# Transformer layer with FFNs, delta-rule and sparse attention mixing, gated projection

A Trainium2 kernel in Tile, and a series of changes to it. Each change is traced through the code, then its result is given.

The kernel runs one layer over 512 tokens: a feed-forward block, a mixer that joins a gated delta rule with sparse attention, a second feed-forward block and a gated projection. Weights arrive through `wchunk`, which splits each chunk into a high and a low `F32R` part, and `mm3` multiplies the parts on the tensor engine into 512-column PSUM tiles. In the delta rule, `chunk_blocks` visits four chunks of 128 tokens, forms key-key blocks `BT` and key-query blocks `KQs` for eight heads each, and `solve` and `levels` invert the triangular blocks before `chain` uses them. Pools open and close in stack order on the left and right of SBUF, and tiles of one tag share slots. Semaphores generated from the recorded reads and writes of each tile order the engines and DMAs.

## The inputs

The reference program's inputs, by name, type and shape:

~~~text
x: float32 [1, 512, 1024]
p: float32 [1, 1, 512, 256]
ffn1_norm_pre: float32 [1, 1024]
ffn1_norm_post: float32 [1, 1024]
ffn1_w_in: float32 [1, 1024, 5632]
ffn1_w_out: float32 [1, 2816, 1024]
mix_norm_pre: float32 [1, 1024]
mix_norm_post: float32 [1, 1024]
mix_w_in: float32 [1, 1024, 6232]
conv_w: float32 [1, 4, 1536]
a_log: float32 [1, 8]
dt_bias: float32 [1, 8]
dn_norm_g: float32 [1, 64]
idx_k_norm_g: float32 [1, 64]
w_br_a: float32 [1, 512, 1024]
w_br_b: float32 [1, 512, 1024]
mix_w_out: float32 [1, 1024, 1024]
ffn2_norm_pre: float32 [1, 1024]
ffn2_norm_post: float32 [1, 1024]
ffn2_w_in: float32 [1, 1024, 5632]
ffn2_w_out: float32 [1, 2816, 1024]
ple_norm_pre: float32 [1, 1024]
ple_norm_post: float32 [1, 1024]
ple_w_gate: float32 [1, 1024, 1024]
ple_w_proj: float32 [1, 256, 1024]
~~~

## The kernel

This version passes the check below. Parts that the changes do not touch are left out, as marked.

~~~python
from contextlib import ExitStack
import concourse.bass as bass
import concourse.tile as tile
from concourse import mybir
from concourse._compat import with_exitstack
F32 = mybir.dt.float32
F32R = mybir.dt.float32r
AF = mybir.ActivationFunctionType
ALU = mybir.AluOpType
AX = mybir.AxisListType
PSUM = bass.MemoryType.PSUM
DRAM = bass.MemoryType.DRAM
T = 512
D = 1024
KT = 8
FT = 22
EPS = 1e-6
BIG = 1e30
FILL = -3.3e38
TAKEN = -3.4e38
C_ID, C_G, C_TRI, C_CB, C_COS, C_SIN = 0, 128, 136, 264, 392, 424
C_N = 456
P_CONV, P_ALOG, P_DT, P_DN, P_IK = 0, 48, 56, 64, 128
P_N = 192
G_F1, G_MIX, G_F2, G_PLE = 0, 2, 4, 6
@with_exitstack
def layer_kernel(ctx, tc, x, pT, wf1, wo1, wfm, wsm, wtm, wbr, wout, wf2, wo2, wgate, wproj,
                 gains, consts, params, out):
    nc = tc.nc
    V, A, G, PE, SY = nc.vector, nc.scalar, nc.gpsimd, nc.tensor, nc.sync
    cp = ctx.enter_context(tc.tile_pool(name="cp", bufs=1))
    wp = ctx.enter_context(tc.tile_pool(name="wp", bufs=3))
    up = ctx.enter_context(tc.tile_pool(name="up", bufs=1))
    sp = ctx.enter_context(tc.tile_pool(name="sp", bufs=2))
    hp = ctx.enter_context(tc.tile_pool(name="hp", bufs=1))
    dp = ctx.enter_context(tc.tile_pool(name="dp", bufs=1, space=DRAM))
    pp_ = ctx.enter_context(tc.tile_pool(name="psum", bufs=4, space=PSUM))
# ... lines 38 to 40 left out
    def pool(name, side="left"):
        return tc.tile_pool(name=name, bufs=1, reuse_waits="tile", side=side)
    def mmp(name="mm"):
        return pp_.tile([128, 512], F32, name=name, tag="mm")
    def axp(name="ax"):
        return pp_.tile([128, 512], F32, name=name, tag="ax")
    cst = cp.tile([128, C_N], F32, name="cst")
    prm = cp.tile([128, P_N], F32, name="prm")
# ... lines 49 to 53 left out
    ones = cp.tile([128, 128], F32, name="ones")
    V.memset(ones, 1.0)
    mhalf = cp.tile([128, 32], F32, name="mhalf")
    V.memset(mhalf, -0.5)
    def rsqrt(out_, in_, n, inner=None):
        e = mhalf[:, :n]
        if inner:
            e = e.rearrange("p (a b) -> p a b", b=inner)
        G.tensor_tensor(out_, in_, e, op=ALU.pow)
    def gain_row(i):
        return bass.AP(tensor=gains.tensor, offset=gains.offset + i * D, ap=[[0, 128], [1, D]])
    def wchunk(src, n=1024, dst=None, eng=None):
        raw = wp.tile([128, 1024], F32, name="raw", tag="raw", bufs=2)
        SY.dma_start(raw[:, :n], src)
        if dst is None:
            hi = wp.tile([128, 1024], F32R, name="whi", tag="whi", bufs=3)
            lo = wp.tile([128, 1024], F32R, name="wlo", tag="wlo", bufs=3)
        else:
            hi, lo = dst
        A.copy(hi[:, :n], raw[:, :n])
        (eng or V).tensor_sub(lo[:, :n], raw[:, :n], hi[:, :n].bitcast(F32))
        return hi, lo
    def mm3(ps, l, r, start, stop):
        PE.matmul(ps, l[0], r[0], start=start, stop=False)
        PE.matmul(ps, l[0], r[1], start=False, stop=False)
        PE.matmul(ps, l[1], r[0], start=False, stop=stop)
    def cols(pair, a, b):
        return pair[0][:, a:b], pair[1][:, a:b]
    def tr(dst, src, n=128):
        PE.transpose(dst, src, ident[:n, :n])
    SEG = (slice(0, 256), slice(256, 512))
    ALL = slice(0, T)
    def new_u():
        return (up.tile([128, KT, T], F32R, name="uhi"), up.tile([128, KT, T], F32R, name="ulo"))
    def u_at(u, k, n):
        return u[0][:, k, n], u[1][:, k, n]
    def inv_rms(ss, half):
        ms = sp.tile([128, 1], F32, name="ms", bufs=4)
        f = 4.0 if half else 1.0
        V.tensor_scalar(ms, ss, f / D, f * EPS, op0=ALU.mult, op1=ALU.add)
        r = sp.tile([128, 1], F32, name="rinv", bufs=4)
        rsqrt(r, ms, 1)
        return r
    def first_u(tt, h, u, t):
        hs = sp.tile([128, 1], F32, name="hs", bufs=4)
        A.activation(t, h[:, tt, :], AF.Square, accum_out=hs)
        V.tensor_scalar(t, h[:, tt, :], inv_rms(hs, False), None, op0=ALU.mult)
        tk = slice(tt * 128, tt * 128 + 128)
        for j in range(2):
            pt = axp("put")
# ... lines 104 to 106 left out
            for i in range(4):
                k = 4 * j + i
                g = cst[:, C_G + k:C_G + k + 1]
                pv = pt[:, i * 128:(i + 1) * 128]
                A.activation(u[0][:, k, tk], pv, AF.Copy, scale=g)
            for i in range(4):
                k = 4 * j + i
                g = cst[:, C_G + k:C_G + k + 1]
                pv = pt[:, i * 128:(i + 1) * 128]
                V.scalar_tensor_tensor(u[1][:, k, tk], pv, g, u[0][:, k, tk].bitcast(F32),
                                       op0=ALU.mult, op1=ALU.subtract)
    def make_u(tt, h, gn, u, t):
        hs = sp.tile([128, 1], F32, name="hs", bufs=4)
        A.activation(t, h[:, tt, :], AF.Square, accum_out=hs)
        r = inv_rms(hs, False)
        V.scalar_tensor_tensor(t, h[:, tt, :], r, gn, op0=ALU.mult, op1=ALU.mult)
        tk = slice(tt * 128, tt * 128 + 128)
        for j in range(2):
            pt = axp("put")
# ... lines 126 to 129 left out
            ks = slice(4 * j, 4 * j + 4)
            A.copy(u[0][:, ks, tk], pv)
            V.tensor_sub(u[1][:, ks, tk], pv, u[0][:, ks, tk].bitcast(F32))
    def out_proj(nj, load, lhs, order1, order2, held, half, ys, gp, finish, free, evac=None, lead=0, held0=0, split=False):
        sums = [sp.tile([128, 3], F32, name=f"sums{tt}", bufs=1) for tt in range(4)]
        junk = env.small.tile([128, T], F32, name="junk")
        def part(ps, tt, w, j, start, stop, lo=0, hi=512):
            tk = slice(tt * 128, tt * 128 + 128)
            for i in range(2):
                mm3(ps[:, lo:hi], lhs(2 * j + i, tk), cols(w, i * 512 + lo, i * 512 + hi), start and i == 0, stop and i == 1)
        def done(tt, ch, ps, n, lo=0, hi=512):
            c = slice(ch * 512 + lo, ch * 512 + hi)
            src = ps[:, lo:hi]
            if evac is not None:
                src = evac(tt, c, src)
            A.activation(junk[:, lo:hi], src, AF.Square, accum_out=sums[tt][:, n:n + 1])
            V.tensor_tensor(ys[tt][:, c], src, gp[:, c], op=ALU.mult)
        def close(tt, n):
            ss = sp.tile([128, 1], F32, name="ss", bufs=4)
            if n == 2:
                V.tensor_tensor(ss, sums[tt][:, 0:1], sums[tt][:, 1:2], op=ALU.add)
            else:
                V.tensor_reduce(ss, sums[tt], axis=AX.X, op=ALU.add)
            finish(tt, inv_rms(ss, half))
        for ch, order in ((0, order1), (1, order2)):
# ... lines 155 to 158 left out
            for tt in range(4):
                for a, j in enumerate(order[:n0]):
                    part(ps[tt], tt, ws[a], j, a == 0, a == nj - 1)
            for a, j in enumerate(order[:n]):
                if a < n0:
                    continue
                w = load(ch, j, None)
                for tt in range(4):
                    part(ps[tt], tt, w, j, a == 0, a == nj - 1)
            ws = [load(ch, j, a if ch else None) for a, j in enumerate(order[n:])]
            for tt in range(4):
                cut = ((0, 256), (256, 512)) if split and ch and tt == 3 else ((0, 512),)
                for i, (lo, hi) in enumerate(cut):
                    if i:
                        ps[tt] = axp("acc2")
                    for a, j in enumerate(order[n:]):
                        part(ps[tt], tt, ws[a], j, n + a == 0, n + a == nj - 1, lo, hi)
                    if ch and tt == 3 and hi == 512:
# ... lines 177 to 180 left out
    def start_tiles(tiles, u):
        for si, n in enumerate(SEG):
            for i, (w, r, ev) in enumerate(tiles):
                ps = (mmp if si == 0 else axp)("p0")
                for k in range(KT):
                    mm3(ps[:r, n], cols(w, k * r, (k + 1) * r), u_at(u, k, n), k == 0, k == KT - 1)
                ev(n, ps)
    def sandwich_tail(h, ys, gn, u):
        def finish(tt, r):
            V.scalar_tensor_tensor(h[:, tt, :], ys[tt], r, h[:, tt, :], op0=ALU.mult, op1=ALU.add)
            make_u(tt, h, gn, u, ys[tt])
        return finish
    def start_weights(fp, wf, n, slots):
        for i in range(n):
            dst = None
            if i >= slots:
                c = 14 + 2 * (i - slots)
                dst = (fp.tile([128, 1024], F32R, name=f"xh{i}", tag=f"hid{c}"),
                       fp.tile([128, 1024], F32R, name=f"xl{i}", tag=f"hid{c + 1}"))
            yield wchunk(wf[i], dst=dst, eng=G if wf is wf2 and i > 1 else None)
    def ffn(fp, free, wf, wo, h, u, gi, gn_i, first):
        hid = [None] * FT
        marks = []
        g = {}
        def ev(f, part):
            def run(n, ps):
                if part == 0:
                    if f == 2 and len(first) == 6:
                        t = g[f] = fp.tile([128, T], F32, name="gt", tag="gt")
                    else:
                        t = g[f] = sp.tile([128, T], F32, name="gt", tag="t512", bufs=2)
# ... lines 212 to 220 left out
        def hid_tile(f):
            return fp.tile([128, 2, T], F32R, name=f"hid{f}")
        nf = len(first) // 2
        for f in range(nf):
            hid[f] = hid_tile(f)
        start_tiles([(w, 128, ev(i // 2, i % 2)) for i, w in enumerate(first)], u)
        for f in range(nf, FT):
            hid[f] = hid_tile(f)
# ... lines 229 to 234 left out
        gp = env.small.tile([128, D], F32, name="gp")
        gn = env.small.tile([128, D], F32, name="gn")
# ... lines 237 to 239 left out
        ys = [env.small.tile([128, D], F32, name=f"ys{tt}") for tt in range(4)]
        u2 = new_u()
        def load(ch, j, a):
            dst = None
            if a is not None:
                dst = [fp.tile([128, 1024], F32R, name=f"xo{a}{i}", tag=f"hid{14 + 2 * a + i}") for i in range(2)]
            return wchunk(wo[ch, j], dst=dst)
        order2 = list(range(7, 11)) + list(range(0, 7))
        out_proj(11, load, lambda f, tk: (hid[f][:, 0, tk], hid[f][:, 1, tk]), list(range(11)), order2, 4, True,
                 ys, gp, sandwich_tail(h, ys, gn, u2), free)
        return u2
    hdram = dp.tile([128, 4, D], F32, name="hdram")
    gd = dp.tile([16, 128, T], F32, name="gd")
    ybd = dp.tile([128, KT, T], F32, name="ybd")
    dgd = dp.tile([4, 32, 32, 32], F32, name="dgd")
    zd = dp.tile([4, 32, 32, 32], F32, name="zd")
    rowd = dp.tile([2, 4, 8, 128], F32, name="rowd")
    h = hp.tile([128, 4, D], F32, name="h", tag="hz")
    with pool("s1", "right") as small:
# ... lines 259 to 261 left out
        xt = [small.tile([128, D], F32, name=f"ys{i}") for i in range(2)]
# ... lines 263 to 265 left out
        gn = small.tile([128, D], F32, name="gn")
# ... lines 267 to 284 left out
    mx_pool, mix_pool, tail_pool = ExitStack(), ExitStack(), ExitStack()
    mx = mx_pool.enter_context(pool("mx"))
    mp = mix_pool.enter_context(pool("mixp"))
    sm = mp.tile([128, 4, 88], F32, name="sm")
    def fm_mm(ps, w):
        for k in range(KT):
            mm3(ps, cols(w, k * 128, (k + 1) * 128), u_at(u, k, ALL), k == 0, k == KT - 1)
    def conv_mm(j):
# ... lines 293 to 295 left out
        y = sp.tile([128, T], F32, name="cy", tag="t512", bufs=2)
# ... lines 297 to 301 left out
        if j < 8:
            dst = (qT, kT)[j // 4][:, j % 4, :]
        else:
            dst = mx.tile([128, T], F32, name="vfm", tag="gst", bufs=3)
        A.activation(dst, y, AF.Silu)
        return dst
    def conv_tr(j, dst):
        pr = j % 4
        pt = axp("pct")
        for c in range(4):
            tr(pt[:, c * 128:c * 128 + 128], dst[:, c * 128:c * 128 + 128])
        pt = pt.rearrange("p (c h d) -> p c h d", h=2, d=64)
        hs = slice(2 * pr, 2 * pr + 2)
        def by_head(a):
            return a[:, :, hs][:, :, :, None].to_broadcast([128, 4, 2, 64])
        def tok(a):
            return a[:, :, pr * 128:pr * 128 + 128].rearrange("p c (h d) -> p c h d", d=64)
        if j < 8:
            sq = mx.tile([128, T], F32, name="sq", tag="grl", bufs=2).rearrange("p (c h d) -> p c h d", h=2, d=64)
# ... lines 321 to 326 left out
    def gate_ev(j):
        t = mx.tile([128, T], F32, name="gst", bufs=3)
        def run(n, ps):
            A.activation(t[:, n], ps[:, n], AF.Tanh, scale=0.5)
            if n.stop == T:
                SY.dma_start(gd[j], t)
        return run
    def gate_tile(j, after=None):
        w = wchunk(wfm[12 + j])
        pg = mmp("pg")
        for k in range(KT):
            with (tc.issue_after(after.ins) if after is not None and k >= 4 else ExitStack()):
                mm3(pg, cols(w, k * 128, (k + 1) * 128), u_at(u, k, ALL), k == 0, k == KT - 1)
        gate_ev(j)(ALL, pg)
    def gate_load(j):
        t = mx.tile([128, T], F32, name="grl", bufs=2)
        SY.dma_start(t, gd[j])
        return t
    def tm_mm(ps, tt, w):
        for k in range(KT):
            c = (k % 4) * 256
            mm3(ps, u_at(u, k, slice(tt * 128, tt * 128 + 128)), cols(w[k // 4], c, c + 256), k == 0, k == KT - 1)
    def tm_group(g, evac, after=None):
        for ch in range(2):
            w = [wchunk(wtm[4 * g + 2 * ch + i]) for i in range(2)]
            for tt in range(4):
                ps = mmp("ptm")
                tm_mm(ps[:, :256], tt, w)
                evac(tt, slice(ch * 256, ch * 256 + 256), ps[:, :256])
                if after is not None:
                    after()
    sx = [(mp if t in ("kT", "kd", "qT") else mx).tile([128, 2, 1024], F32R, name=f"sx{t}", tag=t)
          for t in ("kT", "kd", "qT", "oa", "ol")]
    sx = [(t[:, 0], t[:, 1]) for t in sx]
    smT = sp.tile([128, T], F32, name="smT", tag="t512", bufs=2)
    xqi = mp.tile([128, 4, T], F32, name="xqi", tag="vbt")
    with tc.high_priority(200):
        w_q = [wchunk(wtm[0]), wchunk(wtm[1])]
        w_g = {8: wchunk(wfm[20])}
        w_q += [wchunk(wtm[2], dst=sx[0]), wchunk(wtm[3], dst=sx[1])]
        w_s = wchunk(wsm, 704, dst=sx[2])
        for i in (9, 10):
            w_g[i] = wchunk(wfm[12 + i], dst=sx[i - 6])
    gev = {j: gate_ev(j) for j in w_g}
    for si, n in enumerate(SEG):
        psum = (mmp if si == 0 else axp)
        def gate(j):
            ps = psum("p0")
            for k in range(KT):
                mm3(ps[:, n], cols(w_g[j], k * 128, (k + 1) * 128), u_at(u, k, n), k == 0, k == KT - 1)
            gev[j](n, ps)
        def small_tile():
            ps = psum("p0")
            for k in range(KT):
                mm3(ps[:88, n], cols(w_s, k * 88, (k + 1) * 88), u_at(u, k, n), k == 0, k == KT - 1)
            A.copy(smT[:88, n], ps[:88, n])
        if si == 1:
            small_tile()
        pq = [psum("p0"), psum("p0")]
        for ch in range(2):
            for i in range(2):
                tm_mm(pq[i][:, ch * 256:ch * 256 + 256], 2 * si + i, w_q[2 * ch:2 * ch + 2])
            if si == 0 and ch == 0:
                gate(8)
        for i in range(2):
            A.activation(xqi[:, 2 * si + i], pq[i], AF.Copy, scale=0.125)
        if si == 0:
            small_tile()
        else:
            gate(8)
        gate(9)
        gate(10)
    att_pool, dsa_pool, gdn_pool = ExitStack(), ExitStack(), ExitStack()
    tp = att_pool.enter_context(pool("att", "right"))
    ap = dsa_pool.enter_context(pool("dsa"))
    qT = mp.tile([128, 4, T], F32, name="qT", tag="qT")
    pst = axp("psmt")
    for tt in range(4):
        tr(pst[:, tt * 88:(tt + 1) * 88], smT[:88, tt * 128:(tt + 1) * 128], 88)
    A.copy(sm, pst[:, 0:352].rearrange("p (t c) -> p t c", c=88))
    def rope(x, hd):
        xv = x.rearrange("p t (h d) -> p t h d", d=64)
        a, b = xv[:, :, :, 0:8], xv[:, :, :, 8:16]
        cb = cos[:, :, None, :].to_broadcast([128, 4, hd, 8])
        sb = sin[:, :, None, :].to_broadcast([128, 4, hd, 8])
        t = [ap.tile([128, 4, hd, 8], F32, name=f"rp{i}", tag=f"rp{i}_{hd}", bufs=1) for i in range(4)]
        V.tensor_tensor(t[0], a, cb, op=ALU.mult)
        V.tensor_tensor(t[1], b, sb, op=ALU.mult)
        V.tensor_tensor(t[2], b, cb, op=ALU.mult)
        V.tensor_tensor(t[3], a, sb, op=ALU.mult)
        V.tensor_tensor(a, t[0], t[1], op=ALU.subtract)
        V.tensor_tensor(b, t[2], t[3], op=ALU.add)
    hz = hp.tile([128, 2, 4, T], F32, name="hz")
    qbT, kbT = hz[:, 0], hz[:, 1]
    ki = ap.tile([128, 4, 128], F32, name="ki")
    kiT = [ap.tile([128, T], F32R, name=f"kiT{i}") for i in range(2)]
    wq = ap.tile([128, 4, 8], F32, name="wq")
    V.tensor_scalar(wq, sm[:, :, 80:88], 8.0 ** -0.5, None, op0=ALU.mult)
    ks = sm[:, :, 16:80]
    ksq = ap.tile([128, 4, 64], F32, name="ksq", bufs=1)
    A.activation(ksq, ks, AF.Square)
    kss = sp.tile([128, 4], F32, name="kss", bufs=1)
    V.tensor_reduce(kss, ksq, axis=AX.X, op=ALU.add)
    V.tensor_scalar(kss, kss, 1.0 / 64, EPS, op0=ALU.mult, op1=ALU.add)
    rki = sp.tile([128, 4], F32, name="rki", bufs=1)
# ... lines 432 to 436 left out
    G.tensor_copy(ki[:, :, 64:128], ki[:, :, 0:64])
    def tm_to_fm(src, dst):
        for pr in range(4):
            pt = axp("ptr")
            for tt in range(4):
                tr(pt[:, tt * 128:(tt + 1) * 128], src[:, tt, pr * 128:(pr + 1) * 128])
            A.copy(dst[:, pr, :], pt)
    def group_rope(g, f, tag, dst, after=None):
        x = ap.tile([128, 4, T], F32, name=f"tm{g}", tag=tag)
        tm_group(g, lambda tt, c, ps: A.activation(x[:, tt, c], ps, AF.Copy, scale=f), after)
        rope(x, 8)
        tm_to_fm(x, dst)
    qiT = [mp.tile([128, 4, T], F32R, name=f"qi{i}", tag=t) for i, t in enumerate(("kT", "kd"))]
    qiT = [qiT[hd // 4][:, hd % 4, :] for hd in range(8)]
# ... lines 451 to 466 left out
    for tt in (3, 2, 1):
        S = 128 * (tt + 1)
        sc = tp.tile([128, S], F32, name=f"sc{tt}")
        for hd in range(8):
            pd = axp("pd")
            for i in range(2):
                PE.matmul(pd[:, :S], qiT[hd][:, tt * 128:(tt + 1) * 128], kiT[i][:, :S], start=i == 0, stop=i == 1)
            rl = tp.tile([128, T], F32, name="rl", tag="at", bufs=3)
            A.activation(rl[:, :S], pd[:, :S], AF.Relu)
# ... lines 476 to 485 left out
    def drip(n):
        for _ in range(min(n, len(rounds))):
            tt, r = rounds.pop(0)
            sc = works[tt]
            m8 = sp.tile([128, 8], F32, name="m8", bufs=3)
            V.max(m8, sc)
            V.match_replace(sc, m8, sc, TAKEN)
            if r == 15:
                V.tensor_scalar(sc, sc, TAKEN, BIG, op0=ALU.not_equal, op1=ALU.mult)
    def g32(name):
        return mp.tile([128, 4, 8], F32, name=name)
    def bc64(ap_):
        return ap_[:, :, None].to_broadcast([128, 8, 64])
    def v64(ap_):
        return ap_.rearrange("p (h d) -> p h d", d=64)
# ... lines 501 to 514 left out
    eal = mp.tile([128, 8], F32, name="eal")
# ... lines 516 to 521 left out
    pgc = axp("pgc")
    PE.matmul(pgc[:, 0:32], tri, g_.rearrange("p a b -> p (a b)"), start=True, stop=True)
    PE.matmul(pgc[:, 32:64], ones, g_.rearrange("p a b -> p (a b)"), start=True, stop=True)
    gcs = mp.tile([128, 3, 4, 8], F32, name="gcs")
    A.copy(gcs[:, 0], pgc[:, 0:32].rearrange("p (a b) -> p a b", b=8))
    A.copy(gcs[:, 1], pgc[:, 32:64].rearrange("p (a b) -> p a b", b=8))
    V.tensor_tensor(gcs[:, 2], gcs[:, 1], gcs[:, 0], op=ALU.subtract)
    ex = mp.tile([128, 3, 4, 8], F32, name="ex")
# ... lines 530 to 532 left out
    group_rope(1, -0.125, "tmC", qbT, lambda: drip(1))
    group_rope(2, 1.0, "tmA", kbT, lambda: drip(1))
    vb = tp.tile([128, 4, T], F32, name="vb")
    tm_group(3, lambda tt, c, ps: A.activation(vb[:, tt, c], ps, AF.Copy), lambda: drip(1))
    dsa_pool.close()
    for j in (11, 12):
        gate_tile(j)
        drip(4)
    kT = mp.tile([128, 4, T], F32, name="kT")
    kd = mp.tile([128, 4, T], F32, name="kd")
    ssq, ssk, rq, rk, s8, s82, rkb, sbt = [g32(n) for n in ("ssq", "ssk", "rq", "rk", "s8", "s82", "rkb", "sbt")]
    rows = mp.tile([128, 2, 4, 8], F32, name="rows")
    vbt = mp.tile([128, 4, T], F32, name="vbt")
    gp = gdn_pool.enter_context(pool("gdn"))
    BT = gp.tile([128, 32, 128], F32, name="BT")
    KQs = gp.tile([128, 32, 128], F32, name="KQs")
    def chunk_blocks():
        for c in range(4):
            tk = slice(c * 128, c * 128 + 128)
            us = slice(8 * c, 8 * c + 8)
            kbr = mx.tile([128, 4, 128], F32, name="kbr", tag="grl", bufs=2)
            for hh in range(2):
                SY.dma_start(kbr[64 * hh:64 * hh + 64], rowd[1, c, hh::2][None].to_broadcast([64, 4, 128]))
            V.tensor_tensor(kbr, kT[:, :, tk], kbr, op=ALU.mult)
            for h4 in range(2):
                DT = tp.tile([128, 4, 128], F32, name="DT", tag="at", bufs=3)
                SY.dma_start(DT, rowd[0, c, 4 * h4:4 * h4 + 4][None].to_broadcast([128, 4, 128]))
                G.affine_select(DT, DT, pattern=[[0, 4], [1, 128]], compare_op=ALU.is_ge, fill=-BIG,
                                base=0, channel_multiplier=-1)
                V.tensor_tensor(DT, DT, gcs[:, 0, c, 4 * h4:4 * h4 + 4][:, :, None].to_broadcast([128, 4, 128]),
                                op=ALU.subtract)
                A.activation(DT, DT, AF.Exp)
                pA = [mmp("pA") for _ in range(2)]
                for i2 in range(2):
                    pr = 2 * h4 + i2
                    for hh in range(2):
                        hb = slice(64 * hh, 64 * hh + 64)
                        PE.matmul(pA[hh][:, i2 * 128:i2 * 128 + 128], kT[hb, pr, tk], kbr[hb, pr, :],
                                  start=True, stop=True)
                        PE.matmul(pA[hh][:, 256 + i2 * 128:384 + i2 * 128], kT[hb, pr, tk], qT[hb, pr, tk],
                                  start=True, stop=True)
                for hh in range(2):
                    u0 = 8 * c + 4 * h4 + hh
                    d2 = DT[:, hh::2, :]
                    for dst, o in ((BT, 0), (KQs, 256)):
                        V.tensor_tensor(dst[:, u0:u0 + 3:2, :], pA[hh][:, o:o + 256].rearrange("p (a b) -> p a b", b=128),
                                        d2, op=ALU.mult)
                yield
            for b in range(4):
                bs = slice(32 * b, 32 * b + 32)
                SY.dma_start(dgd[b, us].rearrange("u j i -> j u i"), BT[bs, us, bs])
    blocks = chunk_blocks()
    ztmp = gp.tile([128, 256], F32, name="ztmp")
    late = []
    for j in list(range(4, 8)) + list(range(4)) + list(range(8, 12)):
        drip(1)
        late.append((j, conv_mm(j)))
        if j != 4:
            conv_tr(*late.pop(0))
        if j == 0:
            V.tensor_scalar(ssk, ssk, EPS, None, op0=ALU.add)
            rsqrt(rk, ssk, 32, 8)
        if j == 2:
            tc.keep_in_program_order(V.tensor_tensor(rkb, rk, beta, op=ALU.mult))
            V.tensor_copy(rows[:, 0], gcs[:, 0])
            V.tensor_tensor(rows[:, 1], rkb, rk, op=ALU.mult)
            V.scalar_tensor_tensor(sbt, rows[:, 1], -1.0, ex[:, 0], op0=ALU.mult, op1=ALU.mult)
            prow = axp("prow")
            tr(prow[:64, 0:128], rows.rearrange("p s a b -> p (s a b)"))
            rowT = mp.tile([128, 128], F32, name="rowT")
# ... lines 603 to 616 left out
    obt = mx.tile([128, 4, T], F32, name="obt", tag="oa")
    units = [(tt, 2 * p + i) for p in range(4) for tt in (3, 0, 2, 1) for i in range(2)]
    ats, pts, pos, rss = {}, {}, {}, {}
    def att_soft(i):
        tt, hd = units[i]
        S = 128 * (tt + 1)
        b, pr = 64 * (hd % 2), hd // 2
        pa = axp("pat")
        PE.matmul(pa[:, :S], qbT[b:b + 64, pr, tt * 128:tt * 128 + 128], kbT[b:b + 64, pr, :S],
                  start=True, stop=True)
        at = tp.tile([128, T], F32, name="at", bufs=3)
        nm = sp.tile([128, 1], F32, name="nm", bufs=4)
        V.tensor_tensor_reduce(at[:, :S], pa[:, :S], bias[tt], 1.0, BIG, ALU.add, ALU.min, nm)
        sm1 = sp.tile([128, 1], F32, name="sm1", bufs=4)
        A.activation(at[:, :S], at[:, :S], AF.Exp, bias=nm, scale=-1.0, accum_out=sm1)
        rs = sp.tile([128, 1], F32, name="rs", bufs=6)
# ... lines 633 to 635 left out
    def att_tr(i):
        tt, hd = units[i]
        S = 128 * (tt + 1)
        at = ats.pop(i)
        ppt = axp("ppt")
        for s_ in range(tt + 1):
            tr(ppt[:, s_ * 128:(s_ + 1) * 128], at[:, s_ * 128:(s_ + 1) * 128])
        pt = tp.tile([128, T], F32, name="pt", bufs=2)
        (A.copy if hd % 4 else V.tensor_copy)(pt[:, :S], ppt[:, :S])
        pts[i] = pt
    def att_pv(i):
        tt, hd = units[i]
        if hd % 2 == 0:
            pos[0] = mmp("pob")
        po, pt = pos[0], pts.pop(i)
        c = slice(64 * (hd % 2), 64 * (hd % 2) + 64)
        for s_ in range(tt + 1):
            PE.matmul(po[:, c], pt[:, s_ * 128:(s_ + 1) * 128], vb[:, s_, hd * 64:(hd + 1) * 64],
                      start=s_ == 0, stop=s_ == tt)
        A.activation(obt[:, tt, hd * 64:hd * 64 + 64], po[:, c], AF.Copy, scale=rss.pop(i))
    def solve():
        dz = mx.tile([128, 2, 32, 32], F32, name="dz", tag="ol")
# ... lines 658 to 668 left out
        ZC, XC, Z = Dg, Zt, BT
# ... lines 670 to 676 left out
    for i in range(len(units) + 3):
# ... lines 678 to 681 left out
        if i == 7:
            for _ in blocks:
                pass
            ZC, XC, Z = solve()
# ... lines 686 to 691 left out
    ob = hp.tile([128, 2, 4, T], F32R, name="ob", tag="hz")
    ob_hi, ob_lo = ob[:, 0], ob[:, 1]
    for tt in range(4):
        tk = slice(tt * 128, tt * 128 + 128)
        pt = axp("pobt")
        for pr in range(4):
            tr(pt[:, pr * 128:pr * 128 + 128], obt[:, tt, pr * 128:pr * 128 + 128])
        pt = pt.rearrange("p (a b) -> p a b", b=128)
        A.activation(ob_hi[:, :, tk], pt, AF.Copy, scale=0.5)
        V.scalar_tensor_tensor(ob_lo[:, :, tk], pt, 0.5, ob_hi[:, :, tk].bitcast(F32), op0=ALU.mult, op1=ALU.subtract)
    att_pool.close()
    gp2 = gdn_pool.enter_context(pool("gdn2", "right"))
    def g2(name, shape=(128, T)):
        return gp2.tile(list(shape), F32, name=name, tag="g2", bufs=7)
    def y_b(m2):
        wb = wchunk(wbr[m2])
        for mi in range(2):
            m = 2 * m2 + mi
            py = mmp("pyb")
            for k in range(4):
                c = mi * 512 + k * 128
                mm3(py, cols(wb, c, c + 128), (ob_hi[:, k, :], ob_lo[:, k, :]), k == 0, k == 3)
            t = gate_load(8 + m)
            y = mx.tile([128, T], F32, name="yb", tag="gst", bufs=3)
            V.scalar_tensor_tensor(y, t, 1.0, py, op0=ALU.add, op1=ALU.mult)
            SY.dma_start(ybd[:, m, :], y)
    oah = mx.tile([128, 4, 4, 128], F32R, name="oah", tag="oa")
    zs = gp2.tile([128, 4, T], F32, name="zs")
    zs = [zs[:, tt] for tt in range(4)]
    Sb = [sp.tile([128, 4, 128], F32, name=f"S{i}", tag="t512", bufs=2) for i in range(2)]
# ... lines 722 to 724 left out
    def levels(c):
        us = slice(8 * c, 8 * c + 8)
        pw = axp("pw")
        for i in range(8):
            u_ = 8 * c + i
            for p0 in (0, 64):
                PE.matmul(pw[p0 + 32:p0 + 64, i * 32:i * 32 + 32], BT[p0:p0 + 32, u_, p0 + 32:p0 + 64],
                          XC[p0:p0 + 32, u_, :], start=True, stop=True, tile_position=(p0, p0 + 32))
        yield
        WN = g2("WN", (128, 2, 8, 32))
        W, NX = WN[:, 0], WN[:, 1]
# ... lines 736 to 738 left out
        for i in range(8):
            u_ = 8 * c + i
            for p0 in (32, 96):
                PE.matmul(pdx[p0:p0 + 32, i * 32:i * 32 + 32], ZC[p0:p0 + 32, u_, :], W[p0:p0 + 32, i, :],
                          start=True, stop=True, tile_position=(p0, p0))
        yield
        XW = g2("XW", (128, 8, 64))
# ... lines 746 to 755 left out
        for i in range(8):
            PE.matmul(pw2[64:128, i * 64:i * 64 + 64], BT[0:64, 8 * c + i, 64:128], X11[:, i, :],
                      start=True, stop=True, tile_position=(0, 64))
        yield
        W2 = XW
        A.copy(W2[64:128], pw2[64:128].rearrange("p (a b) -> p a b", b=64))
        pdz = axp("pdz")
        for i in range(8):
            PE.matmul(pdz[0:64, i * 64:i * 64 + 64], W2[64:128, i, :], Z[64:128, 8 * c + i, 64:128],
                      start=True, stop=True, tile_position=(64, 0))
        V.tensor_scalar(Z[0:64, us, 64:128], pdz[0:64].rearrange("p (a b) -> p a b", b=64), -1.0, None, op0=ALU.mult)
    def chain(c):
        tk = slice(c * 128, c * 128 + 128)
        S0, S1 = Sb[c % 2], Sb[(c + 1) % 2]
        KQ = KQs[:, 8 * c:8 * c + 8]
        if c > 0:
            pP = axp("pP")
            for pr in range(4):
                PE.matmul(pP[:, pr * 128:pr * 128 + 128], kT[:, pr, tk], S0[:, pr, :], start=True, stop=True)
            rhs = g2("rhs")
            V.tensor_tensor(v64(rhs), v64(pP), bc64(sbt[:, c, :]), op=ALU.mult)
# ... lines 777 to 781 left out
        for hd in range(8):
            hc = slice(hd * 64, hd * 64 + 64)
            PE.matmul(pvn[:, hc], Z[:, 8 * c + hd, :], rhs[:, hc], start=True, stop=True)
        vn = g2("vn")
        A.copy(vn, pvn)
        if c < 3:
            pS = axp("pS")
            for pr in range(4):
                cc = slice(pr * 128, pr * 128 + 128)
                PE.matmul(pS[:, cc], kd[:, c, cc], vn[:, cc], start=True, stop=True)
            for hh in range(2):
                hb = slice(64 * hh, 64 * hh + 64)
                V.tensor_tensor(S1[hb, :, hb], S0[hb, :, hb],
                                ex[hb, 1, c, hh::2][:, :, None].to_broadcast([64, 4, 64]), op=ALU.mult)
                V.tensor_tensor(S1[hb, :, hb], S1[hb, :, hb],
                                pS.rearrange("p (a b) -> p a b", b=128)[hb, :, hb], op=ALU.add)
        o = g2("o")
        if c > 0:
            pQ = axp("pQ")
            for pr in range(4):
                PE.matmul(pQ[:, pr * 128:pr * 128 + 128], qT[:, pr, tk], S0[:, pr, :], start=True, stop=True)
            V.tensor_tensor(v64(o), v64(pQ), bc64(ex[:, 0, c, :]), op=ALU.mult)
        po = axp("po")
        for hd in range(8):
            hc = slice(hd * 64, hd * 64 + 64)
            PE.matmul(po[:, hc], KQ[:, hd, :], vn[:, hc], start=True, stop=True)
        if c > 0:
            V.tensor_tensor(o, o, po, op=ALU.add)
# ... lines 810 to 815 left out
        fa = sp.tile([128, 8], F32, name="fa", bufs=2)
# ... lines 817 to 821 left out
    def finish_b(c):
        o, fa = os_[c]
        tc.keep_in_program_order(V.tensor_tensor(fa, fa, s8[:, c, :], op=ALU.mult))
        V.tensor_tensor(v64(o), v64(o), bc64(fa), op=ALU.mult)
        V.tensor_tensor(o, o, zs[c], op=ALU.mult)
    def finish_c(c):
        o, _ = os_[c]
        pot = axp("pot")
        for pr in range(4):
            t = PE.transpose(pot[:, pr * 128:pr * 128 + 128], o[:, pr * 128:pr * 128 + 128], ident)
            if pr == 0:
                tc.keep_in_program_order(t)
        marks.append(t)
        pot = pot.rearrange("p (a b) -> p a b", b=128)
        A.activation(oah[:, c], pot, AF.Copy, scale=0.5)
        V.scalar_tensor_tensor(oal[:, c], pot, 0.5, oah[:, c].bitcast(F32), op0=ALU.mult, op1=ALU.subtract)
# ... lines 838 to 846 left out
    oal = mx.tile([128, 4, 4, 128], F32R, name="oal", tag="ol")
# ... lines 848 to 858 left out
    if True:
        tl = tail_pool.enter_context(pool("tail"))
        mgh = tl.tile([128, KT, T], F32R, name="mgh")
        mgl = tl.tile([128, KT, T], F32R, name="mgl")
        gpt = small.tile([128, D], F32, name="gp")
        gnt = small.tile([128, D], F32, name="gn")
        ys = [small.tile([128, D], F32, name=f"ys{tt}") for tt in range(4)]
        h = hp.tile([128, 4, D], F32, name="h2", tag="hz")
        for tt in range(4):
            SY.dma_start(h[:, tt, :], hdram[:, tt, :])
        for m2 in range(4):
            wb = wchunk(wbr[4 + m2])
            for mi in range(2):
# ... lines 872 to 877 left out
                ybm = mx.tile([128, T], F32, name="ybm", tag="gst", bufs=3)
# ... lines 879 to 887 left out
        xo = {0: [tl.tile([128, 1024], F32R, name=f"xo{i}") for i in range(2)],
              1: [tl.tile([128, 1024], F32R, name=f"xp{i}") for i in range(2)],
              2: [tl.tile([128, 1024], F32R, name=f"xq{i}") for i in range(2)]}
        out_proj(4, lambda ch, j, a: wchunk(wout[ch, j], dst=xo.get(a)),
                 lambda k, tk: (mgh[:, k, tk], mgl[:, k, tk]), list(range(4)), list(range(4)), 4, False, ys, gpt,
                 sandwich_tail(h, ys, gnt, u2), lambda: (tail_pool.close(), mx_pool.close()), held0=2)
        u = u2
# ... lines 895 to 899 left out
    def proj_mm(w, psum):
        out_ = []
        for tt in range(4):
            ps = psum("pj")
            tk = slice(tt * 128, tt * 128 + 128)
            for k in range(2):
                mm3(ps, (pt_[0][:, k, tk], pt_[1][:, k, tk]), cols(w, k * 512, k * 512 + 512), k == 0, k == 1)
            out_.append(ps)
        return out_
    pj = [proj_mm(wpj[0], mmp), proj_mm(wpj[1], axp)]
    with pool("pl") as pp:
        wg = [(pp.tile([128, 1024], F32R, name=f"wgh{i}"), pp.tile([128, 1024], F32R, name=f"wgl{i}"))
              for i in range(6)]
        gp = small.tile([128, D], F32, name="gp")
        A.dma_start(gp, gain_row(G_PLE + 1))
        proj = [pp.tile([128, D], F32, name=f"pj{tt}") for tt in range(4)]
        ys = [small.tile([128, D], F32, name=f"ys{tt}") for tt in range(4)]
# ... lines 917 to 919 left out
        def load(ch, j, a):
            return wchunk(wgate[ch, j], dst=wg[j] if ch == 0 else wg[2 + j] if j >= 2 else None)
        def sig_mul(tt, c, ps):
            A.activation(ys[tt][:, c], ps, AF.Tanh, scale=0.5)
            V.scalar_tensor_tensor(proj[tt][:, c], ys[tt][:, c], 1.0, proj[tt][:, c], op0=ALU.add, op1=ALU.mult)
            return proj[tt][:, c]
        def finish(tt, r):
            for c in (slice(0, 512), slice(512, 1024)):
                V.scalar_tensor_tensor(h[:, tt, c], ys[tt][:, c], r, h[:, tt, c], op0=ALU.mult, op1=ALU.add)
                SY.dma_start(out[tt][:, c], h[:, tt, c])
        out_proj(4, load, lambda k, tk: u_at(u, k, tk), list(range(4)), list(range(4)), 4, False, ys, gp, finish,
                 lambda: None, evac=sig_mul, lead=2, split=True)
_G = ["ffn1_norm_pre", "ffn1_norm_post", "mix_norm_pre", "mix_norm_post",
      "ffn2_norm_pre", "ffn2_norm_post", "ple_norm_pre", "ple_norm_post"]
_ARGS = ["x", "pT", "wf1", "wo1", "wfm", "wsm", "wtm", "wbr", "wout", "wf2", "wo2", "wgate", "wproj",
         "gains", "consts", "params"]
def _layout(x, p, ffn1_norm_pre, ffn1_norm_post, ffn1_w_in, ffn1_w_out,
            mix_norm_pre, mix_norm_post, mix_w_in, conv_w, a_log, dt_bias,
            dn_norm_g, idx_k_norm_g, w_br_a, w_br_b, mix_w_out,
            ffn2_norm_pre, ffn2_norm_post, ffn2_w_in, ffn2_w_out,
            ple_norm_pre, ple_norm_post, ple_w_gate, ple_w_proj):
    import numpy as np
    given = dict(locals())
    a = {k: np.asarray(v) for k, v in given.items() if k != "np"}
    def fm(w):
        k, n = w.shape
        return w.reshape(k // 128, 128, n // 128, 128).transpose(2, 1, 0, 3).reshape(n // 128, 128, k)
    def ffn_in(w):
        g, u = fm(w[:, :2816]), fm(w[:, 2816:])
        return np.stack([g, u], axis=1).reshape(44, 128, 1024)
    out = {}
    def tm(w):
        k, n = w.shape
        return w.reshape(k // 256, 2, 128, 2, 512).transpose(3, 0, 2, 1, 4).reshape(2, k // 256, 128, 1024)
    out["x"] = a["x"][0].reshape(4, 128, 1024)
    out["pT"] = a["p"][0, 0].T.reshape(2, 128, 512).transpose(1, 0, 2).reshape(128, 1024)
    for i in (1, 2):
        out[f"wf{i}"] = ffn_in(a[f"ffn{i}_w_in"][0])
        out[f"wo{i}"] = tm(a[f"ffn{i}_w_out"][0])
    w = a["mix_w_in"][0]
    o = np.cumsum([0, 512, 512, 512, 512, 8, 8, 512, 512, 512, 512, 64, 8, 1024, 1024])
    c = [w[:, o[i]:o[i + 1]] for i in range(14)]
    out["wfm"] = fm(np.concatenate([c[0], c[1], c[2], c[12], c[13]], axis=1))
    out["wsm"] = np.concatenate([c[4], c[5], c[10], c[11]], axis=1).reshape(8, 128, 88).transpose(1, 0, 2).reshape(128, 704)
    tg = np.stack([c[9], c[6], c[7], c[8], c[3]])
    out["wtm"] = tg.reshape(5, 2, 4, 128, 2, 256).transpose(0, 4, 1, 3, 2, 5).reshape(20, 128, 1024)
    br = np.stack([fm(a["w_br_b"][0]), fm(a["w_br_a"][0])])
    out["wbr"] = br.reshape(2, 4, 2, 128, 512).transpose(0, 1, 3, 2, 4).reshape(8, 128, 1024)
    out["wout"] = tm(a["mix_w_out"][0])
    out["wgate"] = tm(a["ple_w_gate"][0])
    out["wproj"] = tm(a["ple_w_proj"][0]).reshape(2, 128, 1024)
    pr = np.zeros((128, P_N), np.float32)
    out["gains"] = np.stack([a[n][0] for n in _G])
    pr[:, P_CONV:P_CONV + 48] = a["conv_w"][0].reshape(4, 12, 128).transpose(2, 1, 0).reshape(128, 48)
    pr[:, P_ALOG:P_ALOG + 8] = a["a_log"][0]
    pr[:, P_DT:P_DT + 8] = a["dt_bias"][0]
    pr[:, P_DN:P_DN + 64] = a["dn_norm_g"][0]
    pr[:, P_IK:P_IK + 64] = a["idx_k_norm_g"][0]
    out["params"] = pr
    cs = np.zeros((128, C_N), np.float32)
    r = np.arange(128)
    cs[:, C_ID:C_ID + 128] = np.eye(128)
    cs[:, C_G:C_G + 8] = a["ffn1_norm_pre"][0].reshape(8, 128).T
    cs[:, C_TRI:C_TRI + 128] = r[:, None] <= r[None, :]
    cs[:, C_CB:C_CB + 128] = np.where(r[None, :] <= r[:, None], 0.0, BIG)
    inv = (500000.0 ** (-np.arange(0, 16, 2) / 16.0)).astype(np.float32)
    ang = np.arange(512, dtype=np.float32)[:, None] * inv[None, :]
    for at, f in ((C_COS, np.cos), (C_SIN, np.sin)):
        cs[:, at:at + 32] = f(ang.astype(np.float64)).reshape(4, 128, 8).transpose(1, 0, 2).reshape(128, 32)
    out["consts"] = cs
    return {k: np.ascontiguousarray(v, dtype=np.float32) for k, v in out.items()}
def kernel(**inputs):
    import numpy as np
    import concourse.bacc as bacc
    from concourse.bass_utils import run_bass_kernel_spmd
    nc = bacc.Bacc("TRN2", target_bir_lowering=False, num_devices=1)
    arrays = _layout(**inputs)
    args = [nc.dram_tensor(n, arrays[n].shape, F32, kind="ExternalInput").ap() for n in _ARGS]
    args.append(nc.dram_tensor("out", (4, 128, 1024), F32, kind="ExternalOutput").ap())
    with tile.TileContext(nc, schedule_with_timeline_sim=True) as tc:
        layer_kernel(tc, *args)
    r = run_bass_kernel_spmd(nc, [arrays], core_ids=[0])
    return np.asarray(r.results[0]["out"]).reshape(1, 512, 1024)
~~~

## The check

Each version is built for the chip and then run in the instruction-level simulator with its race detector on. The run must end, and the outputs must be finite and agree with the reference within bounds. A version can fail by a data race (a PSUM bank conflict among them), a semaphore race, a deadlock, NaN or inf, wrong values, a read of memory that it has not written, or a refusal by the build. The simulator fills memory that was never written with NaN and refuses most reads of bytes that still belong to an earlier tile. Tile gives a tile its slot at its first write; tiles of one tag take their slots in the order in which the code first writes them, while other ready work may be reordered; a deadlock over slots is found when the kernel is built.

## Change 1, to the kernel above

~~~diff
--- before.py
+++ after.py
@@ -574,9 +574,9 @@
                 for hh in range(2):
                     u0 = 8 * c + 4 * h4 + hh
                     d2 = DT[:, hh::2, :]
-                    for dst, o in ((BT, 0), (KQs, 256)):
-                        V.tensor_tensor(dst[:, u0:u0 + 3:2, :], pA[hh][:, o:o + 256].rearrange("p (a b) -> p a b", b=128),
-                                        d2, op=ALU.mult)
+                    prod = pA[hh].rearrange("p (a w b) -> p w a b", w=2, b=128)
+                    for w, dst in enumerate((BT, KQs)):
+                        V.tensor_tensor(dst[:, u0:u0 + 3:2, :], prod[:, w], d2, op=ALU.mult)
                 yield
             for b in range(4):
                 bs = slice(32 * b, 32 * b + 32)
~~~

The change replaces the two column slices that the `V.tensor_tensor` calls take from `pA[hh]` with one rearranged view, `prod`, indexed by `w` for `BT` and `KQs`. Two things are to be checked: whether `prod[:, w]` has the shape of `d2` and of `dst[:, u0:u0 + 3:2, :]`, and whether its columns are those where the matmuls put the `kbr` and `qT` products respectively.

`pA[hh]` has 512 columns, so splitting them as `(a w b)` with `w=2` and `b=128` gives `a` = 2, and `prod[:, w]` is [128, 2, 128]. `DT[:, hh::2, :]` takes two of four heads, and `u0:u0 + 3:2` takes units `u0` and `u0 + 2`. The shapes agree, so nothing refuses the call.

In `prod`, index (w, a, b) names column a·256 + w·128 + b. The matmuls still write the `kbr` products at 0–127 and 128–255 and the `qT` products at 256–383 and 384–511. `prod[:, 0]` therefore takes 0–127 and 256–383: `BT` unit `u0` is right, but unit `u0 + 2` receives the key-query scores of `i2` = 0.

`kbr` is `kT` times the row factor `rowd[1, c]`, which comes from `rows[:, 1]`, that is `beta` over `ssk`; `qT` enters its matmul without that factor, so its scores keep their raw size. The diagonal 32 by 32 parts of the unscaled blocks are written to `dgd` before `solve()` runs, and the blocks stay in `BT` for `levels`, which multiplies `BT` by `XC`, `ZC` by `W`, `BT` by `X11`, and last `W2` by `Z` into `pdz`. The magnitudes compound through these products until sums in `pdz` leave the fp32 range.

Verdict: it produces NaN or inf.

Result: the version produced NaN or inf.

~~~text
NonfiniteError: pdz_6469 has 7 nonfinite elements, 0.0213623046875%
~~~

## Change 2, to the kernel above

~~~diff
--- before.py
+++ after.py
@@ -399,7 +399,8 @@
     att_pool, dsa_pool, gdn_pool = ExitStack(), ExitStack(), ExitStack()
     tp = att_pool.enter_context(pool("att", "right"))
     ap = dsa_pool.enter_context(pool("dsa"))
-    qT = mp.tile([128, 4, T], F32, name="qT", tag="qT")
+    kq = mp.tile([128, 2, 4, T], F32, name="kq", tag="qT")
+    qT = kq[:, 1]
     pst = axp("psmt")
     for tt in range(4):
         tr(pst[:, tt * 88:(tt + 1) * 88], smT[:88, tt * 128:(tt + 1) * 128], 88)
@@ -567,10 +568,8 @@
                     pr = 2 * h4 + i2
                     for hh in range(2):
                         hb = slice(64 * hh, 64 * hh + 64)
-                        PE.matmul(pA[hh][:, i2 * 128:i2 * 128 + 128], kT[hb, pr, tk], kbr[hb, pr, :],
-                                  start=True, stop=True)
-                        PE.matmul(pA[hh][:, 256 + i2 * 128:384 + i2 * 128], kT[hb, pr, tk], qT[hb, pr, tk],
-                                  start=True, stop=True)
+                        PE.matmul(pA[hh][:, i2 * 256:i2 * 256 + 256].rearrange("p (w b) -> p w b", b=128),
+                                  kT[hb, pr, tk], kq[hb, :, pr, tk], start=True, stop=True)
                 for hh in range(2):
                     u0 = 8 * c + 4 * h4 + hh
                     d2 = DT[:, hh::2, :]
@@ -992,7 +991,7 @@
     import numpy as np
     import concourse.bacc as bacc
     from concourse.bass_utils import run_bass_kernel_spmd
-    nc = bacc.Bacc("TRN2", target_bir_lowering=False, num_devices=1)
+    nc = bacc.Bacc("TRN2", target_bir_lowering=False, num_devices=1, dynamic_dma_scratch_size=1024)
     arrays = _layout(**inputs)
     args = [nc.dram_tensor(n, arrays[n].shape, F32, kind="ExternalInput").ap() for n in _ARGS]
     args.append(nc.dram_tensor("out", (4, 128, 1024), F32, kind="ExternalOutput").ap())
~~~

The change makes `qT` the second half of a double-size tile `kq`, merges each pair of `pA` matmuls into one over `kq[hb, :, pr, tk]`, and sets `dynamic_dma_scratch_size=1024`. Two things are to be checked: whether `kq[:, 0]` holds the scaled keys when those matmuls read it, and whether the columns they write in `pA[hh]` are those the `BT` and `KQs` products read.

`kq` is [128, 2, 4, 512] in `F32`, 16 KiB per partition, and `qT = kq[:, 1]` is its upper 8 KiB. The convolution writes `(qT, kT)[j // 4][:, j % 4, :]`, hence only that half. The row DMAs and `V.tensor_tensor(kbr, kT[:, :, tk], kbr, op=ALU.mult)` still fill `kbr`, a separate `mx` tile under tag `grl`. The name `kq` is new in this diff, and the diff writes nothing to `kq[:, 0]`.

The lower half of the slot has an earlier owner. The `sx` tile for `"qT"` has the same tag and is [128, 2, 1024], 8 KiB, and `w_s = wchunk(wsm, 704, dst=sx[2])` put weights there. The first merged matmul reads `kq[hb, :, pr, tk]`, whose half 0 lies in those bytes, so the read is refused. A chip would multiply keys by old weights.

The matmuls write column i2·256 + w·128, while the products read `o:o + 256` as two `i2` values of one kind. That second fault mixes `BT` and `KQs`, but it is met later: the vector engine reads `pA[hh]` only after the matmul.

Verdict: it reads memory that it has not written, or goes out of bounds.

Result: the version read memory that it had not written, or went out of bounds.

~~~text
RuntimeError: Attempt to read data for sbuf tensor kq_3153 (id: 335) accessed memory that's potentially conflicting with
  - sxqT_2690 (line 358, id: 313)
~~~

## Change 3, to the kernel above

~~~diff
--- before.py
+++ after.py
@@ -399,7 +399,8 @@
     att_pool, dsa_pool, gdn_pool = ExitStack(), ExitStack(), ExitStack()
     tp = att_pool.enter_context(pool("att", "right"))
     ap = dsa_pool.enter_context(pool("dsa"))
-    qT = mp.tile([128, 4, T], F32, name="qT", tag="qT")
+    kq = mp.tile([128, 2, 4, T], F32, name="kq", tag="qT")
+    qT = kq[:, 1]
     pst = axp("psmt")
     for tt in range(4):
         tr(pst[:, tt * 88:(tt + 1) * 88], smT[:88, tt * 128:(tt + 1) * 128], 88)
@@ -550,7 +551,7 @@
         for c in range(4):
             tk = slice(c * 128, c * 128 + 128)
             us = slice(8 * c, 8 * c + 8)
-            kbr = mx.tile([128, 4, 128], F32, name="kbr", tag="grl", bufs=2)
+            kbr = kq[:, 0, :, tk]
             for hh in range(2):
                 SY.dma_start(kbr[64 * hh:64 * hh + 64], rowd[1, c, hh::2][None].to_broadcast([64, 4, 128]))
             V.tensor_tensor(kbr, kT[:, :, tk], kbr, op=ALU.mult)
@@ -567,10 +568,8 @@
                     pr = 2 * h4 + i2
                     for hh in range(2):
                         hb = slice(64 * hh, 64 * hh + 64)
-                        PE.matmul(pA[hh][:, i2 * 128:i2 * 128 + 128], kT[hb, pr, tk], kbr[hb, pr, :],
-                                  start=True, stop=True)
-                        PE.matmul(pA[hh][:, 256 + i2 * 128:384 + i2 * 128], kT[hb, pr, tk], qT[hb, pr, tk],
-                                  start=True, stop=True)
+                        PE.matmul(pA[hh][:, i2 * 256:i2 * 256 + 256].rearrange("p (w b) -> p w b", b=128),
+                                  kT[hb, pr, tk], kq[hb, :, pr, tk], start=True, stop=True)
                 for hh in range(2):
                     u0 = 8 * c + 4 * h4 + hh
                     d2 = DT[:, hh::2, :]
@@ -992,7 +991,7 @@
     import numpy as np
     import concourse.bacc as bacc
     from concourse.bass_utils import run_bass_kernel_spmd
-    nc = bacc.Bacc("TRN2", target_bir_lowering=False, num_devices=1)
+    nc = bacc.Bacc("TRN2", target_bir_lowering=False, num_devices=1, dynamic_dma_scratch_size=1024)
     arrays = _layout(**inputs)
     args = [nc.dram_tensor(n, arrays[n].shape, F32, kind="ExternalInput").ap() for n in _ARGS]
     args.append(nc.dram_tensor("out", (4, 128, 1024), F32, kind="ExternalOutput").ap())
~~~

The change puts `kbr` and `qT` in the two halves of a tile `kq`, merges each pair of `pA` matmuls into one, and sets `dynamic_dma_scratch_size=1024`. Two things are to be checked: whether `kq[:, 0, :, tk]` holds the finished `kbr` product before the merged matmul reads it, and whether `pA[hh][:, o:o + 256]` selects one product for both values of `i2`.

`kbr = kq[:, 0, :, tk]` is [128, 4, 128]. Two `SY.dma_start` calls fill its partition halves from `rowd[1, c, hh::2]`, and `V.tensor_tensor` multiplies it in place by `kT[:, :, tk]`. The merged matmul reads the same bytes of the same tile, so the recorded dependencies make it wait for the product, and the product for both DMAs. Each `c` has its own 128 columns, so no chunk overwrites another. This place holds.

The output `pA[hh][:, i2 * 256:i2 * 256 + 256]` is viewed as `(w b)`: the `kbr` product of `i2` lands at i2·256 and the `qT` product at i2·256 + 128. The readers still take 0–255 for `BT` and 256–511 for `KQs`. `BT` unit `u0` gets columns 0–127, its own block, but unit `u0 + 2` gets 128–255, the key-query scores of `i2` = 0.

Those scores lack the row factor that `kbr` carries. They pass through `solve()` and the repeated products of `levels`, with `BT` entering again at `W` and `W2`, and the growth overflows fp32 in `pdz`.

Verdict: it produces NaN or inf.

Result: the version produced NaN or inf.

~~~text
NonfiniteError: pdz_6433 has 7 nonfinite elements, 0.0213623046875%
~~~

## Change 4, to the kernel above

~~~diff
--- before.py
+++ after.py
@@ -399,7 +399,8 @@
     att_pool, dsa_pool, gdn_pool = ExitStack(), ExitStack(), ExitStack()
     tp = att_pool.enter_context(pool("att", "right"))
     ap = dsa_pool.enter_context(pool("dsa"))
-    qT = mp.tile([128, 4, T], F32, name="qT", tag="qT")
+    kq = mp.tile([128, 2, 4, T], F32, name="kq", tag="qT")
+    qT = kq[:, 1]
     pst = axp("psmt")
     for tt in range(4):
         tr(pst[:, tt * 88:(tt + 1) * 88], smT[:88, tt * 128:(tt + 1) * 128], 88)
@@ -550,7 +551,7 @@
         for c in range(4):
             tk = slice(c * 128, c * 128 + 128)
             us = slice(8 * c, 8 * c + 8)
-            kbr = mx.tile([128, 4, 128], F32, name="kbr", tag="grl", bufs=2)
+            kbr = kq[:, 0, :, tk]
             for hh in range(2):
                 SY.dma_start(kbr[64 * hh:64 * hh + 64], rowd[1, c, hh::2][None].to_broadcast([64, 4, 128]))
             V.tensor_tensor(kbr, kT[:, :, tk], kbr, op=ALU.mult)
@@ -567,16 +568,14 @@
                     pr = 2 * h4 + i2
                     for hh in range(2):
                         hb = slice(64 * hh, 64 * hh + 64)
-                        PE.matmul(pA[hh][:, i2 * 128:i2 * 128 + 128], kT[hb, pr, tk], kbr[hb, pr, :],
-                                  start=True, stop=True)
-                        PE.matmul(pA[hh][:, 256 + i2 * 128:384 + i2 * 128], kT[hb, pr, tk], qT[hb, pr, tk],
-                                  start=True, stop=True)
+                        PE.matmul(pA[hh][:, i2 * 256:i2 * 256 + 256].rearrange("p (w b) -> p w b", b=128),
+                                  kT[hb, pr, tk], kq[hb, :, pr, tk], start=True, stop=True)
                 for hh in range(2):
                     u0 = 8 * c + 4 * h4 + hh
                     d2 = DT[:, hh::2, :]
-                    for dst, o in ((BT, 0), (KQs, 256)):
-                        V.tensor_tensor(dst[:, u0:u0 + 3:2, :], pA[hh][:, o:o + 256].rearrange("p (a b) -> p a b", b=128),
-                                        d2, op=ALU.mult)
+                    prod = pA[hh].rearrange("p (a w b) -> p w a b", w=2, b=128)
+                    for w, dst in enumerate((BT, KQs)):
+                        V.tensor_tensor(dst[:, u0:u0 + 3:2, :], prod[:, w], d2, op=ALU.mult)
                 yield
             for b in range(4):
                 bs = slice(32 * b, 32 * b + 32)
@@ -992,7 +991,7 @@
     import numpy as np
     import concourse.bacc as bacc
     from concourse.bass_utils import run_bass_kernel_spmd
-    nc = bacc.Bacc("TRN2", target_bir_lowering=False, num_devices=1)
+    nc = bacc.Bacc("TRN2", target_bir_lowering=False, num_devices=1, dynamic_dma_scratch_size=1024)
     arrays = _layout(**inputs)
     args = [nc.dram_tensor(n, arrays[n].shape, F32, kind="ExternalInput").ap() for n in _ARGS]
     args.append(nc.dram_tensor("out", (4, 128, 1024), F32, kind="ExternalOutput").ap())
~~~

The change puts `kbr` and `qT` in one tile `kq`, merges each pair of `pA` matmuls, reads `pA[hh]` through `prod`, and sets `dynamic_dma_scratch_size=1024`. Two things are to be checked: whether `prod[:, w]` names the columns the merged matmul writes for half `w` of `kq`, and whether the enlarged `qT` slot fits in SBUF beside the pools open with `mp`.

The merged matmul writes `pA[hh][:, i2 * 256:i2 * 256 + 256]` as `(w b)`, so half `w` of `kq` lands at column i2·256 + w·128. `prod` splits the 512 columns as `(a w b)`, which names a·256 + w·128 + b. With `a` = `i2`, `prod[:, 0]` is 0–127 and 256–383, the two `kbr` products, and `prod[:, 1]` is 128–255 and 384–511, the two `qT` products. They go to units `u0` and `u0 + 2`, whose decays are in `d2`. Half 0 is filled by the row DMAs and the in-place product with `kT` before the matmul reads it, and half 1 by the `Silu` activation.

The `qT` slot grows from 8 to 16 KiB per partition, since 2·4·512 values take 4 bytes each. Tag `grl` keeps its size: `gate_load` still needs 2 KiB per slot. The Trainium skill, "SBUF — State Buffer", puts the software-descriptor scratch at 16 KiB per partition; 1024 bytes return 15 KiB against 8 KiB spent. That scratch serves transfers issued from `G`, and the printed ones start on `SY` or `A`. Every stack of open pools that fitted still fits, with at least 7 KiB more between left and right.

Verdict: it passes the check.

Result: the version passed the check.
